# A change to a kernel

A Trainium2 kernel in Tile. Each change is traced through the code before it is run; then its result is given, and at the end why.

## The inputs

From the reference program:

~~~python
D_MODEL = 1024
BATCH = 1
SEQ = 128
DEPTH = 1
DEC_BATCH = 1
DEC_SEQ = 2048
PAST_LEN = 128
GRID_W = 64
MIX_WIDTH = D_MODEL
A_WIDTH = MIX_WIDTH // 2
B_WIDTH = MIX_WIDTH - A_WIDTH
HEAD_DIM = 64
A_HEADS = A_WIDTH // HEAD_DIM
DECAY_LORA = 64
ICLR_LORA = 64
IN_WIDTH = 4 * A_WIDTH + 4 * B_WIDTH
IN_SPLITS = tuple(int(s) for s in np.cumsum([A_WIDTH] * 4 + [B_WIDTH] * 3))
NORM_EPS = 1e-6
GN_EPS = 64e-5
kernel_name = "bidir_rwkv7_shortconv_hybrid_dit_step"
_drawn_inputs = setup_inputs
def setup_inputs(seed: int = 0) -> dict:
    key = jax.random.key(seed)
    ks = jax.random.split(key, 32)
    f32 = jnp.float32
    L = DEPTH
    def nrm(k, shape, s):
        return jax.random.normal(k, shape, f32) * s
    return {
        "x_prompt": nrm(ks[0], (BATCH, SEQ, D_MODEL), 1.0),
        "x_sample": nrm(ks[1], (DEC_BATCH, DEC_SEQ, D_MODEL), 1.0),
        "c": nrm(ks[2], (DEC_BATCH, D_MODEL), 1.0),
        "state_wkv": nrm(ks[3], (DEC_BATCH, DEPTH, 2, A_HEADS, HEAD_DIM, HEAD_DIM), 0.5),
        "c_ctx": nrm(ks[4], (D_MODEL,), 1.0),
        "w_ada": nrm(ks[5], (L, D_MODEL, 3 * D_MODEL), 0.5 * D_MODEL ** -0.5),
        "b_ada": nrm(ks[6], (L, 3 * D_MODEL), 0.02),
        "norm_g": 1.0 + nrm(ks[7], (L, D_MODEL), 0.02),
        "w_in": nrm(ks[8], (L, D_MODEL, IN_WIDTH), D_MODEL ** -0.5),
        "shift_mu": jax.random.uniform(ks[9], (L, 3, A_WIDTH), f32),
        "decay_w0": jax.random.uniform(ks[10], (L, 2, A_WIDTH), f32, -4.0, 1.0),
        "decay_down": nrm(ks[11], (L, 2, D_MODEL, DECAY_LORA), D_MODEL ** -0.5),
        "decay_up": nrm(ks[12], (L, 2, DECAY_LORA, A_WIDTH), 0.5 * DECAY_LORA ** -0.5),
        "iclr_bias": nrm(ks[13], (L, 2, A_WIDTH), 0.5),
        "iclr_down": nrm(ks[14], (L, 2, D_MODEL, ICLR_LORA), D_MODEL ** -0.5),
        "iclr_up": nrm(ks[15], (L, 2, ICLR_LORA, A_WIDTH), 0.5 * ICLR_LORA ** -0.5),
        "kk_scale": 0.85 + nrm(ks[16], (L, A_WIDTH), 0.05),
        "ka_scale": 1.0 + nrm(ks[17], (L, A_WIDTH), 0.05),
        "bonus_rk": nrm(ks[18], (L, A_WIDTH), 0.1),
        "gn_w": 1.0 + nrm(ks[19], (L, A_WIDTH), 0.02),
        "gn_b": nrm(ks[20], (L, A_WIDTH), 0.02),
        "conv_w": nrm(ks[21], (L, 3, B_WIDTH), 3.0 ** -0.5),
        "w_out": nrm(ks[22], (L, MIX_WIDTH, D_MODEL), MIX_WIDTH ** -0.5),
        "final_g": 1.0 + nrm(ks[23], (D_MODEL,), 0.02),
    }
def setup_inputs(seed=0):
    import zlib
    import numpy as np
    out = dict(_drawn_inputs(seed))
    spreads = {}
    factors = {'state_wkv': 8.0, 'gn_w': 8.0, 'gn_b': 8.0, 'final_g': 2.904}
    for name, (base, spread) in spreads.items():
        noise = np.random.default_rng([zlib.crc32(name.encode()), seed]).standard_normal(out[name].shape)
        drawn = base * np.exp(spread * noise) if base else spread * noise
        out[name] = __import__('jax').numpy.asarray(drawn.astype(out[name].dtype))
    for name, factor in factors.items():
        out[name] = (out[name] * factor).astype(out[name].dtype)
    return out
~~~

## The kernel

This version passes the check below. Parts that the changes do not touch are left out, as marked.

~~~python
import numpy as np
from contextlib import ExitStack
import concourse.bass as bass
from concourse import mybir
from concourse.masks import make_identity
F32 = mybir.dt.float32
F32R = mybir.dt.float32r
BF16 = mybir.dt.bfloat16
AF = mybir.ActivationFunctionType
ALU = mybir.AluOpType
PSUM = bass.MemoryType.PSUM
DRAM = bass.MemoryType.DRAM
NT = 2176
NCTX = 128
BLK = [(0, 384), (384, 384), (768, 384), (1152, 384), (1536, 384), (1920, 256)]
# ... lines 16 to 27 left out
class Pool:
    def __init__(self, K, name, side, bufs=1, space=None):
        kw = dict(space=space) if space else {}
        self.cm = K.tc.tile_pool(name=name, bufs=bufs, side=side, reuse_waits="tile", **kw)
        self.tile = self.cm.__enter__().tile
    def close(self):
        self.cm.__exit__(None, None, None)
def phase1(K):
    nc, tc, A, S = K.nc, K.tc, K.A, K.S
    V, G, P, T = nc.vector, nc.gpsimd, nc.scalar, nc.tensor
    cp = Pool(K, "p1c", "left")
    wp = Pool(K, "p1w", "left", 2)
    hl = Pool(K, "p1h", "left", 2)
# ... lines 41 to 79 left out
    def load_up():
        raw = ta_.tile([128, 2, 2, 512], F32, tag="x", name="upraw", bufs=1)
# ... lines 82 to 84 left out
        hi, lo = [parts[:, i:i + 4].rearrange("p (n d) c -> p n d c", d=2) for i in (0, 4)]
# ... lines 86 to 92 left out
    def load_w(cb):
# ... lines 94 to 97 left out
        raw = wp.tile([128, 8, 128], F32, tag="wr", name=f"wr{cb}_{K.u()}", bufs=2)
# ... lines 99 to 104 left out
    def run(gen):
        for _ in gen:
            pass
    def make_h(j, x):
        t0, n = BLK[j]
# ... lines 110 to 124 left out
        ps = pmm.tile([128, 384], F32, tag="mm", name=f"mm{nm}_{K.u()}")
        products(ps, w, hh, n, range(8))
        return ps
    def products(ps, w, hh, n, ks):
        for k in ks:
            T.matmul(ps[:, :n], w[:, 0, k], hh[:, 0, k, :n], start=k == 0, stop=False)
            T.matmul(ps[:, :n], w[:, 0, k], hh[:, 1, k, :n], start=False, stop=False)
            T.matmul(ps[:, :n], w[:, 1, k], hh[:, 0, k, :n], start=False, stop=k == 7)
# ... lines 133 to 139 left out
    def load_x(j, pool=ta_, tag="x"):
        t0, n = BLK[j]
# ... lines 142 to 153 left out
    def parts_of(t_, n, nm, eng):
        hi = ta_.tile([128, 384], F32R, tag="hsh", name=f"hsh{nm}", bufs=1)
        lo = ta_.tile([128, 384], F32R, tag="vt", name=f"hsl{nm}", bufs=1)
# ... lines 157 to 159 left out
    def part_sum(o, t_, n, nm, eng=G):
        hi, lo = parts_of(t_, n, nm, eng)
        ps = pax.tile([128, 384], F32, tag="ax", name=f"ps{nm}")
# ... lines 163 to 168 left out
    def norm_steps(j, xt, eng=G):
        t0, n = BLK[j]
# ... lines 171 to 178 left out
        ps = part_sum(onf, acc, n, f"q{j}", eng)
# ... lines 180 to 193 left out
            psf.extend(pmm.tile([128, 384], F32, tag="mm", name=f"mmf{i}_{K.u()}") for i in range(len(ws)))
        for ps, w in zip(psf[-len(ws):], ws):
            products(ps, w, hs[0], n, ks)
    psm = {}
    for i, b in enumerate((0, 2, 1, 3)):
        pr = pmm.tile([128, 512], F32, tag="mm", name=f"psrow{b}")
# ... lines 200 to 258 left out
    def shifted(ps, j, mi, g, nm, bufs=2):
        t0, n = BLK[j]
        lo = lat_off(j)
# ... lines 262 to 275 left out
    def spill(name, g, j, t_, nm):
        t0, n = BLK[j]
# ... lines 278 to 280 left out
    spare = []
# ... lines 282 to 287 left out
    def spill2(d, k, g, j, t_):
        t0, n = BLK[j]
# ... lines 290 to 298 left out
    def triangle(g, j, d, al, be, t_):
        t0, n = BLK[j]
        nch, c0 = n // 64, t0 // 64
        x, y = (be, al) if d == 0 else (al, be)
        ps = pax.tile([128, 6, 64], F32, tag="ax", name=f"psA{g}_{j}_{d}")
# ... lines 304 to 313 left out
    def mixA(g, j, ws, hh, lw, pre):
        t0, n = BLK[j]
# ... lines 316 to 320 left out
        tl = lambda tag, b=1: (tp if tag == "sg" else ta_).tile([128, 384], F32, tag=tag, name=f"{tag}_{g}_{j}_{K.u()}", bufs=b)
        wk, wr_ = ws
# ... lines 323 to 336 left out
        for d in range(2):
            cs = slice(g * 128, g * 128 + 128)
            def lup(which):
                ps = pmm.tile([128, 384], F32, tag="mm", name=f"up{which}_{K.u()}")
                hi, lo = up[which, d]
# ... lines 342 to 358 left out
            psa = lup(1)
# ... lines 360 to 388 left out
    def gateA(g, j, ws, hh, bsum):
        t0, n = BLK[j]
        nch = n // 64
        tl = lambda tag, b=1: (tp if tag == "sg" else ta_).tile([128, 384], F32, tag=tag, name=f"{tag}_{g}_{j}_{K.u()}", bufs=b)
# ... lines 393 to 405 left out
        V.scalar_tensor_tensor(heads(vt), mn[:, :m].unsqueeze(3).broadcast_to((128, m, 2, 64)), -1.0 / 64, heads(psv), ALU.mult, ALU.add)
        for i in range(2):
            nc.sync.dma_start(S["vt"][g, :, t0 // 64 + i:t0 // 64 + nch:2], vt[i * 64:i * 64 + 64, :nch // 2])
        psg = dense(wg, hh, n, "g")
        tg = tl("sg", 2)
        P.activation(tg[:, :n], psg[:, :n], AF.Tanh, scale=0.5)
        sg = tg
        V.scalar_tensor_tensor(sg[:, :n], tg[:, :n], 1.0, psg[:, :n], ALU.add, ALU.mult)
# ... lines 414 to 416 left out
        V.scalar_tensor_tensor(q[:, :n], q[:, :n], dcol(D_GBH + g), sg[:, :n], ALU.add, ALU.mult)
        spill("q", g, j, q, "q")
    def convB(g, j, ws, hh):
        t0, n = BLK[j]
        lo = lat_off(j)
        R = (n - lo) // 64
        wc, wu = ws
        r3 = lambda x_: x_.rearrange("p (r c) -> p r c", c=64)
        psc = dense(wc, hh, n, "c")
        ct = tp.tile([128, 384], F32, tag="q1", name=f"ct{g}_{j}", bufs=2)
        P.copy(ct[:, :n], psc[:, :n])
        psu = dense(wu, hh, n, "u")
        cw = [dcol(D_CWH + i * 4 + g) for i in range(3)]
        def taps(o, prev, mid, nxt):
            ts(o, mid, cw[1])
            if prev is not None:
                V.scalar_tensor_tensor(o, prev, cw[0], o, ALU.mult, ALU.add)
            if nxt is not None:
                V.scalar_tensor_tensor(o, nxt, cw[2], o, ALU.mult, ALU.add)
        o = tp.tile([128, 7, 64], F32, tag="ob", name=f"ob{g}_{j}", bufs=2)
        oc = None
        if lo:
# ... lines 439 to 442 left out
        if g < 2:
            rp = rot(rawl, "raw")
            V.tensor_tensor(rp[:, :R, 1:65], r3(ct[:, lo:n]), r3(psu[:, lo:n]), ALU.mult)
# ... lines 446 to 448 left out
        V.tensor_tensor(pv[:, 2:2 + R, :], r3(ct[:, lo:n]), r3(psu[:, lo:n]), ALU.mult)
# ... lines 450 to 465 left out
    def gateB(g, j, ws, hh, conv):
        o, oc, back, m = conv
        t0, n = BLK[j]
        lo = lat_off(j)
        R = (n - lo) // 64
        wg, wb = ws
        r3 = lambda x_: x_.rearrange("p (r c) -> p r c", c=64)
        psg = dense(wg, hh, n, "gb")
        sg = tp.tile([128, 384], F32, tag="sg", name=f"sgb{g}_{j}", bufs=2)
        P.activation(sg[:, :n], psg[:, :n], AF.Tanh, scale=0.5)
        V.scalar_tensor_tensor(sg[:, :n], sg[:, :n], 1.0, psg[:, :n], ALU.add, ALU.mult)
# ... lines 477 to 479 left out
        if lo:
# ... lines 481 to 483 left out
        V.tensor_tensor(bsv[:, 1:1 + R, :], r3(sg[:, lo:n]), r3(psb[:, lo:n]), ALU.mult)
# ... lines 485 to 491 left out
        tok = t0 + lo - 64 * back
        nc.sync.dma_start(dst[:, tok:tok + 64 * m], o[:, :m, :])
    def gate_rows():
        for b in range(2):
            pr = pmm.tile([128, 512], F32, tag="mm", name=f"psgr{b}")
            for k2 in range(4):
                wt = wp.tile([128, 2, 512], F32, tag="wr", name=f"wgate{b}{k2}", bufs=2)
                nc.sync.dma_start(wt[:], A["wada"][4 + b][:, k2 * 2:k2 * 2 + 2])
                mod_rows(pr, wt, (k2 * 2, k2 * 2 + 1))
                yield
            rows = tp.tile([128, 512], F32, tag="pv", name=f"gaterow{b}", bufs=1)
            P.copy(rows[:], pr[:])
            yield
            yield
            pg = pmm.tile([2, 512], F32, tag="mm", name=f"psgate{b}")
            T.matmul(pg[:], sel[:], rows[:], start=True, stop=True)
            gr = tp.tile([2, 512], F32, tag="pv", name=f"gate{b}", bufs=1)
            nc.sync.dma_start(gr[:], A["bgate"][:, b * 512:(b + 1) * 512].broadcast_to((2, 512)))
            V.tensor_tensor(gr[:], pg[:], gr[:], ALU.add)
            nc.sync.dma_start(S["gate"][:, b * 512:(b + 1) * 512], gr[:])
    up = {}
    def lora_down(j, wd, wi, pre):
# ... lines 514 to 516 left out
        for which, (w, fn) in enumerate(((wd, AF.Tanh), (wi, AF.Copy))):
            ps = pre[which] if pre else dense(w, hs[j], n, f"l{which}")
            f = tp.tile([128, 384], F32, tag="q1", name=f"lf{which}_{j}", bufs=2)
            P.activation(f[:, :n], ps[:, :n], fn)
# ... lines 521 to 526 left out
    def coming(j, j2):
        yield from norm_steps(j, load_x(j))
        yield from make_h(j, xb[j])
        yield from norm_steps(j2, load_x(j2))
    for t3, js in enumerate(THIRD):
        wd, wi = wlora if t3 == 0 else (load_w(32), load_w(33))
        lws, pre, conv, sums = {}, {}, {}, {}
        if t3:
            late.append(t3)
# ... lines 536 to 538 left out
        def prepare(j):
            if j not in hs:
# ... lines 541 to 545 left out
                run(make_h(j, xb[j]))
            lws[j] = lora_down(j, wd, wi, psf[:2] if j == 0 else None)
        def turn(h, ga, gb):
# ... lines 549 to 551 left out
            wb = [load_w(cb + gb[0]) for cb in WB[gb[1]]] if gb and not first else []
            for j in js:
# ... lines 554 to 559 left out
                if ga:
                    next(more, None)
                if wb:
                    partB(gb[0], j, gb[1], wb)
                next(early, None)
                if ga:
                    next(more, None)
                if ga == 3 and h and j == js[0] and t3 < 2:
                    run(more)
                    j2 = THIRD[t3 + 1][1]
                    more = make_h(j2, xb[j2])
            if first and gb:
                wb = [load_w(cb + gb[0]) for cb in WB[gb[1]]]
                for j in js:
                    partB(gb[0], j, gb[1], wb)
        def partB(g, j, h, wb):
            if h == 0:
                conv[g, j] = convB(g, j, wb, hs[j])
            else:
                gateB(g, j, wb, hs[j], conv.pop((g, j)))
# ... lines 580 to 583 left out
        if t3 == 2:
            spare.append(ta_.tile([128, 3072], F32, tag="x", name="stages", bufs=1))
            early = K.ahead1(hr.tile([128, 6144], F32, tag="h", name="inv"))
        for g in range(4):
            turn(0, g, (g, 0) if t3 < 2 else {1: (0, 0), 3: (0, 1)}.get(g))
            turn(1, g, (g, 1) if t3 < 2 else None)
        run(more)
        run(early)
        if t3 == 2:
            for p in (pax, ta_, hr, ca):
                p.close()
            early = K.early()
            for g in (1, 2, 3):
                for h in range(2):
                    wb = [load_w(cb + g) for cb in WB[h]]
                    for j in js:
                        partB(g, j, h, wb)
                        for _ in range(4):
                            next(early, None)
        for _ in early:
            pass
    for p in (pmm, tp, hl, wp, cp):
        p.close()
def layout(I):
    f = lambda n: np.asarray(I[n], np.float32)
    x = np.ascontiguousarray(np.concatenate([f("x_prompt")[0], f("x_sample")[0]], 0))
    xt = np.ascontiguousarray(x.T)
# ... lines 611 to 618 left out
            f("ka_scale")[0], f("bonus_rk")[0], f("gn_w")[0], f("gn_b")[0], f("conv_w")[0].reshape(-1), f("norm_g")[0],
            b[:1024], b[1024:2048], f("c")[0], f("c_ctx")]
    vec = np.ascontiguousarray(np.concatenate(rows).reshape(NV, 128).T)
    cst = np.zeros((128, 516), np.float32)
    cst[:64, :64] = 1
    cst[64:, 64:128] = 1
    for s in range(2):
        cst[s::32, 512 + s] = 1
        cst[np.arange(128) // 32 % 2 == s, 514 + s] = 1
    cst[:, 128:512] = (np.arange(384) % 64 != 0).astype(np.float32)
    return dict(x=x, xt=xt, win=win, wup=wup, wada=wada, vec=vec, cst=cst)
SCR = {}
for _d in range(2):
# ... lines 632 to 640 stand in the diff
    D = nc.sync.dma_start
    MF, ME, MG = (0, 1), (2, 3), (4, 5)
    B = Ctx()
    O = Ctx()
    O.line = False
    O.n = 0
    O.scaled = O.last = O.solved = None
    H = (slice(0, 64), slice(64, 128))
    def setup_first():
# ... lines 650 to 656 stand in the diff
        B.I2, B.idt, B.hm = one[:, 768:832], one[:, 832:960], one[:, 960:962]
        B.ops = [[O.r0.tile([128, 2, 8, 64], F32, tag=f"o{i}{d}", name=f"o{i}{d}", bufs=1) for d in range(2)] for i in range(LA + 1)]
        B.low = [O.r0.tile([128, 2, 2, 8, 32], F32, tag=f"a{i}", name=f"a{i}", bufs=1) for i in range(2)]
    def spare(name, dt, tag=None):
        if tag is None:
            return O.rI.tile([128, 1024], dt, tag="ab", name=name, bufs=2)
        return O.r0.tile([128, 1024], dt, tag=tag, name=name, bufs=1)
    def setup_rest():
        O.l0 = Pool(K, "p2l0", "left")
        O.l1 = Pool(K, "p2l1", "left")
        O.p2 = Pool(K, "p2s", "left", 3, PSUM)
        O.pS = Pool(K, "p2S", "left", 3, PSUM)
        cp = O.l0
        vec = cp.tile([128, 4], F32, name="vec2")
        D(vec[:], A["vec"][:, V_GW:V_GW + 4])
        B.gwh = cp.tile([128, 4], F32, name="gwh")
        V.tensor_scalar(B.gwh[:], vec[:], 0.5, None, ALU.mult)
        B.geps = cp.tile([128, 1], F32, name="geps")
        V.memset(B.geps[:], 64e-5)
        B.pc = cp.tile([64, 2, 8, 34], F32, name="pc")
        for d in range(2):
            D(B.pc[:, d], S["pc"][:, d].rearrange("(e c) n -> c e n", c=64))
        B.fg = [O.l1.tile([128, 2, 3, 2, 8, 64], F32, name=f"fg{d}") for d in range(2)]
        for d in range(2):
            for x in range(2):
                for h in range(2):
                    V.tensor_copy(B.fg[d][H[h], x, 0, h], B.I2[H[h]].unsqueeze(1).broadcast_to((64, 8, 64)))
# ... lines 684 to 690 stand in the diff
        if negate:
            P.activation(dst, src, AF.Copy, scale=-1.0)
        else:
            P.copy(dst, src)
# ... lines 695 to 702 stand in the diff
    def tr(*a):
        r = T.transpose(*a)
        if O.line:
            behind(r, O.last)
            O.last = r.ins
    def tl(shape, tag, b, pool=None, dt=F32):
        return (pool or O.l0).tile(shape, dt, tag=tag, name=f"{tag}_{K.u()}", bufs=b)
    stages = []
    for p in range(4):
        for b in range(4):
            stages.append([(0, [(p, 2 + 8 * b + u) for u in range(8)], b), (1, [(p, 2 + 8 * (3 - b) + u) for u in range(8)], 3 - b)])
    stages.insert(15, [(d, [(u // 2, u % 2) for u in range(8)], None) for d in range(2)])
# ... lines 715 to 717 left out
    def partL(s):
        st = Ctx()
        st.g = []
        st.low = B.low[(s % 4 + 3) // 2 % 2][:, s % 2]
        for gi, (d, units, blk) in enumerate(stages[s]):
            g = Ctx()
            st.g.append(g)
            g.d, g.units, g.blk = d, units, blk
            g.ops = B.ops[s % (LA + 1)][d]
            src = S[f"ops{d}"][0:4:3]
            if blk is None:
                for k in range(2):
                    D(g.ops[:, k].rearrange("p (g u) t -> p g (u t)", u=2), src[k, :, 0:128].rearrange("(g p) t -> p g t", p=128))
            else:
                p, c0 = units[0]
                D(g.ops[:].rearrange("p k u t -> p k (u t)"), src[:, p * 128:(p + 1) * 128, c0 * 64:(c0 + 8) * 64].rearrange("k p t -> p k t"))
        for gi, g in enumerate(st.g):
            src = S["lo"][g.d]
            if g.blk is None:
                D(st.low[:, gi].rearrange("r (p u) i -> r p (u i)", u=2), src[:, 0:2].rearrange("(p r) u i -> r p (u i)", r=128))
            else:
                p, c0 = g.units[0]
                D(st.low[:, gi], src[p * 128:p * 128 + 128, c0:c0 + 8])
        return st
    def partI(s):
        ab = tl([128, 32, 32], "ab", 2, O.rI) if s > 4 else tl([128, 32, 32], "ab0", 3, O.rE)
        load_I(s, ab, O.scaled)
        solve(s, ab, tl([128, 16, 32], "zt", 3, O.rI), tl([128, 512], "ztmp", 1, O.rI), tl([128, 16], "dgp", 1, O.rI), O.solved)
    def ahead1(x):
        ab = [x[:, k * 1024:k * 1024 + 1024].rearrange("p (j i) -> p j i", i=32) for k in range(2)]
        zt = [x[:, 2048 + k * 512:2560 + k * 512].rearrange("p (a b) -> p a b", b=32) for k in range(2)]
        for _ in range(4):
            yield
        for k in range(2):
            load_I(k, ab[k], K.mark)
        yield
        for k in range(2):
            for _ in range(2):
                yield
            solve(k, ab[k], zt[k], x[:, 5120:5632], x[:, 5632:5648], K.mark)
            yield
    def load_I(s, ab, after):
        for gi, (d, units, blk) in enumerate(stages[s]):
            for h in range(2):
                dst = ab[h * 64 + gi * 32:h * 64 + gi * 32 + 32].rearrange("p j i -> p (j i)")
                if blk is None:
# ... lines 764 to 766 left out
                behind(D(dst, src), after)
    def solve(s, ab, zt, tmp, dg, after):
        zf = zt[:].rearrange("p a b -> p (a b)")
        behind(G.memset(zt[:], 0.0), after)
        for h in range(2):
            G.memset(zf[h * 64:(h + 1) * 64, h:512:34], 1.0)
        G.tensor_copy(dg[:], ab[:].rearrange("p j i -> p (j i)")[:, 1:1024:66])
        G.tensor_scalar(zf[0:64, 1:512:34], dg[0:64], -1.0, None, ALU.mult)
        tv = tmp[:].rearrange("p (j m) -> p j m", m=16)
        G.tensor_tensor(tv, ab[:, :, 0:32:2], dg[:].unsqueeze(1).broadcast_to((128, 32, 16)), ALU.mult)
        G.tensor_tensor(ab[:, :, 1:32:2], ab[:, :, 1:32:2], tv, ALU.subtract)
        for m in range(15):
            j, kn, n = 2 * m, m + 1, 30 - 2 * m
            tv = tmp[:, :kn * 2 * n].rearrange("p (q r i) -> p q r i", r=2, i=n)
            G.tensor_tensor(tv, ab[:, j:j + 2, j + 2:32].unsqueeze(1).broadcast_to((128, kn, 2, n)),
                            zt[:, :kn, j:j + 2].unsqueeze(3).broadcast_to((128, kn, 2, n)), ALU.mult)
            for r in range(2):
                O.solved = G.tensor_tensor(zt[:, :kn, j + 2:32], zt[:, :kn, j + 2:32], tv[:, :, r], ALU.subtract).ins
        G.dma_start(S["zt"][s].rearrange("h u s b q i -> (h u s b) (q i)"), zf)
    def first_states(g):
        for u, (p, c) in enumerate(g.units):
            if g.blk is None and c == g.d:
                G.memset(g.sv[0:64, u], 0.0)
            elif g.blk is not None and c == (2 if g.d == 0 else 33):
                D(g.sv[0:64, u], S["sti"][:, g.d, 2 * p:2 * p + 2, :])
    def center_states():
        x = O.rE.tile([64, 16, 64], F32, tag="st0", name="st0", bufs=1)
        D(x[:], A["st0"].rearrange("k d h v -> k (d h) v"))
        mn = O.rI.tile([64, 16], F32, tag="dgp", name="st0mean", bufs=1)
        V.tensor_reduce(mn[:], x[:], mybir.AxisListType.X, ALU.add)
        V.tensor_scalar(mn[:], mn[:], -1.0 / 64, None, ALU.mult)
        V.tensor_tensor(x[:], x[:], mn[:].unsqueeze(2).broadcast_to((64, 16, 64)), ALU.add)
        D(S["sti"].rearrange("k d h v -> k (d h) v"), x[:])
    def load_v(dst, units):
        p, c0 = units[0]
        if p == units[-1][0]:
            D(dst.rearrange("t u h v -> t u (h v)"), S["vt"][p, :, c0:c0 + 8])
        else:
            D(dst.rearrange("t (g u) h v -> t g (u h v)", u=2), S["vt"][:, :, 0:2].rearrange("g t u c -> t g (u c)"))
    def load_half(g, us):
        p, c0 = g.units[us.start]
        src = S[f"ops{g.d}"][1:3]
        for h in range(2):
            dst = B.fg[g.d][H[h], :, g.op, h, us].rearrange("c k u t -> c k (u t)")
            if g.blk is not None:
                D(dst, src[:, p * 128 + h * 64:p * 128 + h * 64 + 64, c0 * 64:(c0 + 4) * 64].rearrange("k c t -> c k t"))
            else:
                for k in range(2):
                    D(dst[:, k].rearrange("c (g t) -> c g t", t=128), src[k, :, 0:128].rearrange("(g h c) t -> h c g t", h=2, c=64)[h][:, p:p + 2])
    def partW(s, st):
        for g in st.g:
# ... lines 818 to 820 left out
            g.gs, g.fs = B.fg[g.d][:, 0], B.fg[g.d][:, 1]
        for n in range(2):
            for g in st.g:
                load_half(g, half(g, n))
            if n == 0:
                for g in st.g:
                    g.sv = tl([128, 8, 2, 64], "sv", 4)
                    load_v(g.sv[64:128], g.units)
                    first_states(g)
                st.zc = tl([128, 16, 32], "zc", 1, O.l1)
                for h in range(2):
                    D(st.zc[h:128:2], S["zt"][s][h].rearrange("u s b q i -> (s b q) u i"))
            def product(k, x, nm):
                ps = [ps_tile([128, 4, 128], f"ps{nm}{s}_{gi}_{n}") for gi in range(2)]
                for i in range(4):
                    for gi, g in enumerate(st.g):
                        u = half(g, n).start + i
                        for h in range(2):
                            mm(ps[gi][place(g.d, h), i, :].rearrange("p (b t) -> p b t", b=2), g.ops[H[h], k, u, :], B.fg[g.d][H[h], x, g.io, h, u])
                return ps
            ps = product(0, 1, "F")
            for gi, g in enumerate(st.g):
                g.F.append(tl([128, 4, 128], "F", 4, O.l1))
                V.tensor_tensor(g.F[n][:], ps[gi][:], B.msk[:, MF[g.d]].unsqueeze(1).broadcast_to((128, 4, 128)), ALU.mult)
            yield
            ps = product(1, 0, "G")
            for gi, g in enumerate(st.g):
                us = half(g, n)
                for h in range(2):
                    r = place(g.d, h)
                    copy(g.gs[H[1 - h], 0, h, us], ps[gi][r, :, 0:64])
                    V.tensor_tensor(g.gs[H[1 - h], g.op, h, us], ps[gi][r, :, 64:128], B.msk[r, MG[g.d], 64:128].unsqueeze(1).broadcast_to((64, 4, 64)), ALU.mult)
            yield
    def partU(s, st):
        zr = tl([128, 16, 32], "zr", 1, O.l1)
        r = V.transpose(zr[:].rearrange("p u i -> p (u i)"), st.zc[:].rearrange("p u i -> p (u i)"))
        behind(r, O.scaled)
        yield
        pu = ps_tile([128, 16, 32], f"psU{s}")
        rows = [(slice(sl * 64, sl * 64 + 32), slice(sl * 64 + 32, sl * 64 + 64)) for sl in range(2)]
        for u in range(16):
            for r0, r1 in rows:
                mm(pu[r1, u, :], st.low[r0, u // 8, u % 8], zr[r0, u, :])
        for r0, r1 in rows:
            copy(zr[r1], pu[r1])
        yield
        pw = ps_tile([128, 16, 32], f"psW{s}")
        for u in range(16):
            for r0, r1 in rows:
                mm(pw[r0, u, :], zr[r1, u, :], st.zc[r1, u, :])
        zf = B.zb[:].rearrange("p d u c -> p (d u) c")
        for j in range(2):
            P.activation(zf[:, :, j * 32:j * 32 + 32], st.zc[:], AF.Identity, scale=B.hm[:, j:j + 1])
        for r0, r1 in rows:
            copy(zf[r0, :, 32:64], pw[r0], True)
        yield
    ynew = {}
    held = {}
    pend = []
    def partB(s, st):
        for n in range(2):
            px = [ps_tile([128, 4, 128], f"psX{s}_{gi}_{n}") for gi in range(2)]
            for i in range(4):
                for gi, g in enumerate(st.g):
                    u = half(g, n).start + i
                    for h in range(2):
                        r = place(g.d, h)
                        mm(px[gi][H[1 - h], i, :], B.zb[r, gi, u, :], g.F[n][r, i, :])
            for gi, g in enumerate(st.g):
                g.E.append(tl([128, 4, 2, 128], "E", 4))
                for h in range(2):
                    copy(g.fs[H[1 - h], g.io, h, half(g, n)], px[gi][H[1 - h]].rearrange("p u (b t) -> p b u t", b=2), True)
            yield
            for h2 in range(2):
                for gi, g in enumerate(st.g):
# ... lines 896 to 899 left out
                    for i in range(2):
                        u = us.start + k + i
                        for hd in range(2):
                            for x in range(2):
                                mm(pe[H[x], i, hd, :].rearrange("p (b t) -> p b t", b=2), lt[:, x * g.op, hd, u], rt[:, g.io, hd, u])
                    to = lambda c: g.E[n][:, k:k + 2, :, c].rearrange("p a b c -> p (a b) c")
                    of = lambda c: pe[:].rearrange("p a b c -> p (a b) c")[:, :, c]
                    copy(to(H[0]), of(H[0]))
                    V.tensor_tensor(to(H[1]), of(H[1]), B.msk[:, ME[g.d], 64:128].unsqueeze(1).broadcast_to((128, 4, 64)), ALU.mult)
                yield
    def partS(s, st, nxt):
        sp = {}
        for i in range(8):
            for gi, g in enumerate(st.g):
                d = g.d
                ctx = g.blk is None
                u = i % 4 * 2 + i // 4 if ctx else i
                u = u if d == 0 else 7 - u
                p, c = g.units[u]
                lastc = c == ((1 if d == 0 else 0) if ctx else (33 if d == 0 else 2))
                sv = g.sv
                n, k = (u // 4 if d == 0 else 1 - u // 4), u % 4
                m, q = (u % 2, u // 2) if ctx else (u // 4, u % 4)
                if i == 0 and not ctx and gi in held:
                    G.tensor_copy(sv[0:64, u], held.pop(gi)[:])
                if i % 4 == 0:
                    sp[gi] = O.pS.tile([128, 4, 2, 64], F32, tag="S", name=f"psS{s}_{gi}_{i}")
                for hd in range(2):
                    for x in H:
# ... lines 929 to 935 stand in the diff
                            held[gi] = tl([64, 2, 64], "held", 2)
                            dst = held[gi][:]
                        else:
                            dst = nxt.g[gi].sv[0:64, 0 if d == 0 else 7]
                    else:
                        dst = sv[0:64, u + (1 if d == 0 else -1)]
                    r = V.tensor_tensor(dst, sp[gi][0:64, q], B.pc[0:64, d, 2 * p:2 * p + 2, c:c + 1].broadcast_to((64, 2, 64)), ALU.mult)
                    O.scaled = r.ins
                    if ctx and lastc:
                        D(S["nst"][:, d, 2 * p:2 * p + 2, :], so[:])
                if i % 4 == 3:
                    outputs(g.units[0][0], g.blk, m, sp[gi])
            yield
# ... lines 949 to 955 stand in the diff
        if m in there:
            V.tensor_tensor(y[r], src, y[r], ALU.add)
        else:
            copy(y[r], src)
        there.append(m)
        if len(there) == 4:
            ynew.pop((p, blk))
            pend.append(finish(p, blk, y))
    def finish(p, blk, y):
        t0 = NCTX + 512 * blk if blk is not None else 0
        sg = tl([128, 512], "sg", 1)
        if blk is None:
# ... lines 968 to 970 left out
        def fetch(nm, t_):
            if blk is None:
                D(t_[:].rearrange("p (g t) -> p g t", t=128), S[nm][:, 0:128].rearrange("(g p) t -> p g t", p=128))
            else:
                D(t_[:], S[nm][p * 128:(p + 1) * 128, t0:t0 + 512])
# ... lines 976 to 978 left out
        if blk is None:
            mn = tl([128, 8], "ymn", 1)
            V.tensor_reduce(mn[:], heads(y[:]), mybir.AxisListType.X, ALU.add)
            V.scalar_tensor_tensor(heads(y[:]), per_head(mn), -1.0 / 64, heads(y[:]), ALU.mult, ALU.add)
        w = tl([128, 4, 128], "w", 1)
        P.activation(w[:], y[:], AF.Square)
        yield
        ss = tl([128, 8], "yss", 2)
        V.tensor_reduce(ss[:], heads(w[:]), mybir.AxisListType.X, ALU.add)
        P.activation(ss[:], ss[:], AF.Sqrt, bias=B.geps[:], scale=1.0 / 64)
        yield
        V.reciprocal(ss[:], ss[:])
        V.tensor_tensor(heads(y[:]), heads(y[:]), per_head(ss), ALU.mult)
        q = tl([128, 512], "w", 1)
        fetch("q", q)
        yield
        pt = ps_tile([128, 512], f"psT{K.u()}")
        for i in range(4):
            if blk is None:
# ... lines 998 to 1000 left out
            tr(dst, y[:, i], B.idt[:])
        o = tl([128, 512], "yo", 1)
        for g_, cs in parts:
            V.scalar_tensor_tensor(o[:, cs], pt[:, cs], B.gwh[:, g_:g_ + 1], sg[:, cs], ALU.mult, ALU.mult)
        yield
        V.tensor_tensor(o[:], o[:], q[:], ALU.add)
        if blk is None:
            D(S["mixT"][0:512, 0:128].rearrange("(g p) t -> p g t", p=128), o[:].rearrange("p (g t) -> p g t", t=128))
        else:
            D(S["mixT"][p * 128:(p + 1) * 128, t0:t0 + 512], o[:])
        K.mixed[blk] = K.mixed.get(blk, 0) + 1
        yield
    sts = {}
    K.mixed = {}
    def early():
        setup_first()
        center_states()
        for s in range(5):
            partI(s + 2)
            if s < 2:
                sts[s] = partL(s)
            yield
    def main():
        O.rE.close()
        setup_rest()
        run = lambda gen: [None for _ in gen]
        W = partW(0, sts[0])
# ... lines 1028 to 1034 stand in the diff
        next(W)
        O.line = True
        for _ in range(3):
            next(bb)
        tail = iter(())
        for s in range(NST):
            st = sts.pop(s)
            more = s + 1 < NST
            nil = iter(())
# ... lines 1044 to 1063 stand in the diff
                        for _ in range(3):
                            next(f, None)
                elif c == "T":
# ... lines 1067 to 1073 stand in the diff
                sts[s + LA + 1] = partL(s + LA + 1)
            if 2 <= s and s + 5 < NST:
                partI(s + 5)
        for f in pend:
            for _ in f:
                pass
        for p in (O.pS, O.p2):
            p.close()
        K.rest(tail)
        for p in (O.l0, O.rI, O.r0):
            p.close()
    K.early, K.main, K.spare, K.ahead1 = early, main, spare, ahead1
def layout2(I):
# ... lines 1087 to 1094 left out
        if i in (0, 1, 4, 5):
            m[:64, i, 64:] = c
    i2 = np.concatenate([np.eye(64, dtype=np.float32)] * 2, 0)
    hm = np.zeros((128, 2), np.float32)
    for k in range(2):
        hm[np.arange(128) // 32 % 2 == k, k] = 1
    return dict(st0=st0, one=np.concatenate([m.reshape(128, 768), i2, np.eye(128, dtype=np.float32), hm], 1))
SCR2 = dict(at=(2, 4, 34, 2, 2, 32, 32), lo=(2, 512, 34, 32), zt=(NST, 2, 16, 2, 2, 16, 32), nst=(64, 2, 8, 64), sti=(64, 2, 8, 64))
def phase3(K):
    nc, tc, A, S = K.nc, K.tc, K.A, K.S
    V, G, P, T = nc.vector, nc.gpsimd, nc.scalar, nc.tensor
    D = nc.sync.dma_start
    O = Ctx()
# ... lines 1108 to 1128 stand in the diff
        P.copy(mh[:], mx[:])
        V.tensor_tensor(ml[:], mx[:], mh[:].bitcast(F32), ALU.subtract)
        return mh, ml
    def products(ps, ms, cs, ks, start, stop):
        mh, ml = ms
        for n, k in enumerate(ks):
            hi, lo = wk[k]
            T.matmul(ps[:], mh[:, n], hi[:, cs], start=start and n == 0, stop=False)
# ... lines 1137 to 1167 stand in the diff
        fg = O.l.tile([128, 1024], F32, name="fg")
        D(fg[:], A["fg"].broadcast_to((128, 1024)))
        eps = O.l.tile([128, 1], F32, name="eps3")
        V.memset(eps[:], 1e-6)
        yield
        def tl(shape, tag, i, dt=F32, b=2):
# ... lines 1174 to 1184 stand in the diff
            sq = tl([128, 512], "sq", i, b=1)
# ... lines 1186 to 1199 stand in the diff
            P.activation(ss[:, 0:1], ss[:, 0:1], AF.Sqrt, bias=eps[:], scale=1.0 / 1024)
            V.reciprocal(ss[:, 0:1], ss[:, 0:1])
            for cs in HALF if last else [slice(0, 1024)]:
                V.scalar_tensor_tensor(z[:, cs], z[:, cs], ss[:, 0:1], fg[:, cs], ALU.mult, ALU.mult)
                D(S["y"][t0:t0 + 128, cs], z[:, cs])
            yield
    def rest(gen):
        O.pl = Pool(K, "p3pl", "left", 6, PSUM)
        O.pu = O.pl
        for _ in gen:
# ... lines 1210 to 1216 stand in the diff
                fg=np.ascontiguousarray(f("final_g")[None]))
def build(nc, tc, A, outs):
    K = Ctx()
    K.nc, K.tc, K.A = nc, tc, A
    n = [0]
    def u():
        n[0] += 1
# ... lines 1224 to 1230 stand in the diff
    phase3(K)
    phase2(K)
    phase1(K)
    K.main()
def kernel(**inputs):
    import concourse.bacc as _bacc
    import concourse.tile as _tile
    from concourse.bass_utils import run_bass_kernel_spmd as _run
    L = {**layout(inputs), **layout2(inputs), **layout3(inputs)}
    nc = _bacc.Bacc("TRN2", target_bir_lowering=False, num_devices=1)
    arrays = {f"in_{k}": v for k, v in L.items()}
    A = {k: nc.dram_tensor(f"in_{k}", v.shape, F32, kind="ExternalInput").ap() for k, v in L.items()}
    outs = {"y": nc.dram_tensor("out_y", (NT, 1024), F32, kind="ExternalOutput").ap(),
            "nst": nc.dram_tensor("out_nst", (64, 2, 8, 64), F32, kind="ExternalOutput").ap()}
# ... lines 1245 to 1248 left out
    return (y[None, :NCTX].copy(), y[None, NCTX:].copy(), np.ascontiguousarray(s.transpose(1, 2, 3, 0))[None, None])
~~~

## The check

Each version is built for the chip and then run in the instruction-level simulator with its race detector on. The run must end, and the outputs must be finite and agree with the reference within bounds. A version can fail by a data race, a semaphore race, a deadlock, NaN or inf, wrong values, a read of memory that it has not written, or a refusal by the build. The simulator fills memory that was never written with NaN and refuses most reads of bytes that still belong to an earlier tile. Tile gives a tile its slot at its first write; tiles of one tag take their slots in the order in which the code first writes them, while other ready work may be reordered; a deadlock over slots is found when the kernel is built. The race detector takes semaphore waits and drains, with what follows from them, as order. Queue order serves between TensorE's matmuls and transposes, except in the row-tile case below; on another engine it does not order a compute instruction's write after an earlier compute instruction's read, whatever the distance. It also counts as data races, when nothing orders them, two engines on one PSUM bank and 32-partition quadrant, reads included; two matmuls from different row tiles of one tiling mode into one bank and quadrant; and two Pool instructions in which different Q7 cores both read or both write the same 16 partitions, the cores being counted from each operand's start partition. A wait on an engine's compute instruction covers its earlier compute instructions. Most reads of SBUF or PSUM bytes last written under another tensor's name are refused, padding included.

## Change 1, to the kernel above

~~~diff
--- before.py
+++ after.py
@@ -632,9 +632,9 @@
     SCR[f"ops{_d}"] = (4, 512, NT)
 SCR.update(pc=(512, 2, 34), vt=(4, 64, 34, 128), sg=(512, NT), q=(512, NT), mixT=(1024, NT))
 NST = 17
-LA = 3
-ROUND = "f b L L S u b S b S S U S T U S L S B S L B B".split()
-ROUND_END = "f b L L u S b S b S U S T U S L L S B S B B S".split()
+LA = 2
+ROUND = "f b C L L S u b S b C S S U S T U C S L S B S L C B B".split()
+ROUND_END = "f b C L L u S b S b C S U S T U S C L L S B S B B C S".split()
 def phase2(K):
     nc, tc, A, S = K.nc, K.tc, K.A, K.S
     V, G, P, T = nc.vector, nc.gpsimd, nc.scalar, nc.tensor
@@ -650,7 +650,7 @@
         O.r0 = Pool(K, "p2r0", "right")
         O.rI = Pool(K, "p2rI", "right")
         O.rE = Pool(K, "p2rE", "right")
-        O.pm = Pool(K, "p2m", "right", 2, PSUM)
+        O.pm = Pool(K, "p2m", "right", 1, PSUM)
         one = O.r0.tile([128, 962], F32, name="consts")
         D(one[:], A["one"])
         B.msk = one[:, 0:768].rearrange("p (i t) -> p i t", t=128)
@@ -684,7 +684,7 @@
         B.zb = O.l1.tile([128, 2, 8, 64], F32, name="zb")
     def ps_tile(shape, name):
         O.n += 1
-        if O.pm is not None and O.n % 5 < 2:
+        if O.pm is not None and O.n % 4 == 0:
             return O.pm.tile(shape, F32, tag="m", name=name)
         return O.p2.tile(shape, F32, tag="s", name=name)
     def copy(dst, src, negate=False):
@@ -695,8 +695,8 @@
     def behind(r, ins):
         if ins is not None:
             tc.add_manual_dep(r.ins, ins.name, mybir.DependencyInfo(mybir.DependencyClass.NoSync, mybir.DependencyReason.DATA), reason="order")
-    def mm(*a, **k):
-        r = T.matmul(*a, start=True, stop=True, **k)
+    def mm(*a, start=True, stop=True):
+        r = T.matmul(*a, start=start, stop=stop)
         if O.line:
             behind(r, O.last)
             O.last = r.ins
@@ -929,7 +929,7 @@
                         mm(sp[gi][x, q, hd, :], g.E[n][:, k, hd, x], sv[:, u, hd, :])
                 if not (lastc and not ctx):
                     if ctx and lastc:
-                        so = tl([64, 2, 64], "so", 2)
+                        so = tl([64, 2, 64], "so", 1)
                         dst = so[:]
                     elif (not ctx) and i == 7:
                         if nxt.g[gi].blk is None:
@@ -949,7 +949,7 @@
     def outputs(p, blk, m, ps):
         y, there = ynew.setdefault((p, blk), (None, []))
         if y is None:
-            y = tl([128, 4, 128], "y", 5)
+            y = tl([128, 4, 128], "y", 4)
             ynew[p, blk] = y, there
         r = slice(m * 64, m * 64 + 64)
         src = ps[64:128].rearrange("p q h v -> p q (h v)")
@@ -1028,7 +1028,8 @@
         next(W)
         next(W)
         sts[2] = partL(2)
-        sts[LA] = partL(LA)
+        cc = K.conv(O.pm, mm)
+        next(cc)
         run(partU(0, sts[0]))
         bb = partB(0, sts[0])
         next(W)
@@ -1044,20 +1045,17 @@
             W, uu = (partW(s + 1, sts[s + 1]), partU(s + 1, sts[s + 1])) if more else (nil, nil)
             own, bb = bb, partB(s + 1, sts[s + 1]) if more else nil
             todo = [pend.pop(0) for _ in range(len(pend) if s > NST - 4 else min(1, len(pend)))]
-            if s == NST - 3:
-                O.pm.close()
-                O.pm = None
-                K.weights()
-                tail = K.ahead()
             if s == NST - 1:
                 run(own)
                 O.line = False
                 O.l1.close()
-                run(tail)
+                run(cc)
+                O.pm.close()
+                O.pm = None
                 tail = K.tail()
                 for f in todo:
                     run(f)
-            gens = dict(L=W, b=own, u=uu, U=uu, B=bb, S=partS(s, st, sts.get(s + 1)))
+            gens = dict(L=W, b=own, u=uu, U=uu, B=bb, C=cc, S=partS(s, st, sts.get(s + 1)))
             for c in (ROUND if s < NST - 2 else ROUND_END if more else "S" * 8):
                 if c == "f":
                     for f in todo:
@@ -1067,7 +1065,7 @@
                     for f in todo:
                         run(f)
                 else:
-                    next(gens[c])
+                    next(gens[c], None)
                     if c == "S":
                         next(tail, None)
             if s + LA + 1 < NST:
@@ -1108,21 +1106,16 @@
     wk = {}
     CONV, ATT = (4, 5, 6, 7), (0, 1, 2, 3)
     TILES = [5, 6, 7, 8, 9, 10, 11, 12, 0, 13, 14, 15, 16, 1, 2, 3, 4]
-    AHEAD = TILES[:2]
-    z0 = {}
-    def load_raw(k):
-        raw = O.r.tile([128, 1024], F32, tag="raw", name=f"woraw{k}", bufs=2)
+    def load_k(k, hi, lo, eng, pool, b):
+        raw = pool.tile([128, 1024], F32, tag="raw", name=f"woraw{k}", bufs=b)
         D(raw[:], A["wout"][k * 128:(k + 1) * 128, :])
-        return raw
-    def load_k(k, hi, lo, eng, raw=None):
-        raw = raw or load_raw(k)
         P.copy(hi[:], raw[:])
         eng.tensor_tensor(lo[:], raw[:], hi[:].bitcast(F32), ALU.subtract)
         wk[k] = (hi, lo)
     def load_m(pool, i, ks, b):
         t0 = i * 128
         a = "c" if ks is CONV else "a"
-        mx = O.r.tile([128, 4, 128], F32, tag="raw", name=f"mx{a}{i}", bufs=2)
+        mx = pool.tile([128, 4, 128], F32, tag="raw" if ks is CONV else "mx", name=f"mx{a}{i}", bufs=b)
         D(mx[:], S["mixT"].rearrange("(k p) t -> p k t", p=128)[:, ks[0]:ks[0] + 4, t0:t0 + 128])
         mh = pool.tile([128, 4, 128], F32R, tag=f"mh{a}", name=f"mh{a}{i}", bufs=b)
         ml = pool.tile([128, 4, 128], F32R, tag=f"ml{a}", name=f"ml{a}{i}", bufs=b)
@@ -1137,31 +1130,31 @@
             T.matmul(ps[:], mh[:, n], lo[:, cs], start=False, stop=False)
             T.matmul(ps[:], ml[:, n], hi[:, cs], start=False, stop=stop and n == 3)
     HALF = [slice(0, 512), slice(512, 1024)]
-    def weights():
+    def conv(pm, mm):
         O.r = Pool(K, "p3r", "right")
-        O.pr = Pool(K, "p3pr", "right", 2, PSUM)
-        O.pu = O.pr
-        O.raw = [load_raw(k) for k in CONV[:2]]
-    def ahead():
+        for k in CONV:
+            load_k(k, *[O.r.tile([128, 1024], F32R, name=f"wo{a}{k}") for a in "hl"], V, O.r, 1)
         yield
-        for n, k in enumerate(CONV):
-            load_k(k, *[K.spare(f"wo{a}{k}", F32R, f"o{k - 3}{m}") if n < 2 else O.r.tile([128, 1024], F32R, name=f"wo{a}{k}") for m, a in enumerate("hl")], V, O.raw[n])
-            if n < 2:
-                O.raw.append(load_raw(CONV[n + 2]))
-            yield
-        for i in AHEAD:
-            ms = load_m(O.r, i, CONV, 1)
-            if i not in z0:
-                z0[i] = K.spare(f"z0_{i}", F32, "a0" if z0 else None)
-            for h in range(2):
-                ps = O.pr.tile([128, 512], F32, tag="u", name=f"psa{i}_{h}")
-                products(ps, ms, HALF[h], CONV, True, True)
-                P.copy(z0[i][:, HALF[h]], ps[:])
+        for i in TILES:
+            mh, ml = load_m(O.r, i, CONV, 1)
+            for cs in HALF:
+                ps = pm.tile([128, 512], F32, tag="u", name=f"psc{i}_{cs.start}", bufs=1)
+                for n, k in enumerate(CONV):
+                    hi, lo = wk[k]
+                    for x, w in ((mh, hi), (mh, lo), (ml, hi)):
+                        mm(ps[:], x[:, n], w[:, cs], start=n == 0 and x is mh and w is hi, stop=x is ml and n == 3)
+                    if n == 1:
+                        yield
+                zo = O.r.tile([128, 512], F32, tag="zo", name=f"zo{i}_{cs.start}", bufs=1)
+                P.copy(zo[:], ps[:])
+                D(S["z0"][i * 128:i * 128 + 128, cs], zo[:])
                 yield
     def tail():
         O.l = Pool(K, "p3l", "left")
+        O.pr = Pool(K, "p3pr", "right", 2, PSUM)
+        O.pu = O.pr
         for k in ATT:
-            load_k(k, *[K.spare(f"wo{a}{k}", F32R, ("o00", "o01", "o30", "o31", "a1")[k * 2 + n]) if k * 2 + n < 5 else O.l.tile([128, 1024], F32R, name=f"wo{a}{k}") for n, a in enumerate("hl")], G)
+            load_k(k, *[K.spare(f"wo{a}{k}", F32R, ("o00", "o01", "o10", "o11", "o20", "o21", "a0", "a1")[k * 2 + n]) for n, a in enumerate("hl")], G, O.l, 2)
         gb = O.l.tile([128, 2, 1024], F32, name="gb")
         for s in range(2):
             D(gb[:, s], S["gate"][s:s + 1, :].broadcast_to((128, 1024)))
@@ -1174,11 +1167,12 @@
             return O.l.tile(shape, dt, tag=tag, name=f"{tag}{i}", bufs=b)
         for i in TILES:
             t0 = i * 128
-            mc = load_m(O.r, i, CONV, 1) if i not in z0 else None
             assert K.mixed[(i - 1) // 4 if i else None] == (4 if i else 1)
             ma = load_m(O.l, i, ATT, 2)
             xt = tl([128, 1024], "x3", i)
             D(xt[:], A["x"][t0:t0 + 128, :])
+            zc = tl([128, 1024], "zc", i)
+            D(zc[:], S["z0"][t0:t0 + 128, :])
             z = tl([128, 1024], "z", i)
             s = 1 if i == 0 else 0
             ss = tl([128, 2], "ss", i)
@@ -1186,14 +1180,9 @@
             last = i == TILES[-1]
             for n, cs in enumerate(HALF):
                 ps = O.pu.tile([128, 512], F32, tag="u", name=f"psu{i}_{cs.start}")
-                if mc:
-                    products(ps, mc, cs, CONV, True, False)
-                products(ps, ma, cs, ATT, not mc, True)
-                if mc:
-                    V.tensor_tensor(z[:, cs], ps[:], gb[:, s, cs], ALU.mult)
-                else:
-                    V.tensor_tensor(z[:, cs], ps[:], z0[i][:, cs], ALU.add)
-                    V.tensor_tensor(z[:, cs], z[:, cs], gb[:, s, cs], ALU.mult)
+                products(ps, ma, cs, ATT, True, True)
+                V.tensor_tensor(z[:, cs], ps[:], zc[:, cs], ALU.add)
+                V.tensor_tensor(z[:, cs], z[:, cs], gb[:, s, cs], ALU.mult)
                 (V if last else G).tensor_tensor(z[:, cs], z[:, cs], xt[:, cs], ALU.add)
                 P.activation(sq[:], z[:, cs], AF.Square, accum_out=ss[:, n:n + 1])
             V.tensor_tensor(ss[:, 0:1], ss[:, 0:1], ss[:, 1:2], ALU.add)
@@ -1210,7 +1199,7 @@
             pass
         for p in (O.pl, O.pr, O.l, O.r):
             p.close()
-    K.weights, K.ahead, K.tail, K.rest = weights, ahead, tail, rest
+    K.conv, K.tail, K.rest = conv, tail, rest
 def layout3(I):
     f = lambda n: np.asarray(I[n], np.float32)
     return dict(wout=np.ascontiguousarray(f("w_out")[0]), bgate=np.ascontiguousarray(f("b_ada")[:, 2048:]),
@@ -1224,7 +1213,7 @@
         return n[0]
     K.u = u
     K.S = dict(outs)
-    for name, shape in {**SCR, **SCR2, "gate": (2, 1024)}.items():
+    for name, shape in {**SCR, **SCR2, "gate": (2, 1024), "z0": (NT, 1024)}.items():
         if name not in K.S:
             K.S[name] = tc.dram_tile(list(shape), F32, name=f"scr_{name}")[:]
     K.S["wsp"] = tc.dram_tile([34, 128, 2, 8, 128], F32, name="scr_wsp")[:]
~~~

### Trace

**Step 1, the hunks in order.**
- `LA = 2`; both rounds gain four `C`.
- `p2m` goes to one buffer, and `ps_tile` uses it when `O.n % 4 == 0`.
- `mm` takes explicit `start`/`stop`.
- Tag `so` goes 2→1 and tag `y` goes 5→4, both in `l0`.
- `sts[LA]` is dropped; `cc = K.conv(O.pm, mm)` starts.
- The `NST - 3` block goes; `run(cc)` and the `pm` close move to stage 16; `next` gets a default.
- Phase 3: `load_k` and `load_m` take pools. `conv` writes DRAM `z0` through PSUM tag `u` and SBUF tag `zo`. `tail` reads it into `zc`, with all eight ATT weights in spare tags.
- `build` adds scratch `z0`.

**Step 2, operand ring.** Can `partL(s+3)` hit live operands? Stage s uses `B.ops[s % 3]`, read only by `product` in `partW(s)`, which iteration s-1 traces. The load of s+3 comes at the end of iteration s. `B.low` has four places: s=0..3 give (1,0), (0,1), (0,0), (1,1). Stage s+3 takes the place of s-1, read by `partU(s-1)` in iteration s-2. Stages 0, 1 and 2 are loaded before the loop. This ring is sound.

**Step 3, round counts.** ROUND holds 8 S, 4 L, 3 b, 3 B, 3 of u/U and 4 C. ROUND_END holds 8 S and 4 C. `conv` yields 1 + 17·4 = 69 times. One `next` precedes the loop, stages 0..15 take 64, and `run(cc)` takes the rest. All of `z0` is therefore written before `tail` reads it.

**Step 4, PSUM.** Banks are `p2` 3, `pS` 3 and `pm` tags `m` and `u`, 8 in all. In the tail they are 3+3+2, then 6+2. Does a `start=True` between the two halves of a conv group spoil it? The group yields at n == 1, but tag `u` owns its bank, and the Trainium skill's PSUM page limits the clear to the bank written. The first matmul has start, and (ml, hi) at n == 3 has stop. Legal.

**Step 5, SBUF bytes per partition, all phase 2 pools open.**
- r0: 3872 + 6·4096 + 2·4096 = 36640.
- rI: 8192 + 6144 + 2048 + 64 = 16448.
- O.r: 8·4096 + 4096 (`raw`) + 2·2048 (`mhc`, `mlc`) + 2048 (`zo`) = 43008.
- l1: 49152 (`fg`) + 4096 (`zb`) + 2048 + 2048 + 8192 (`F`) = 65536.
- l0: 96 + 2176 + 16384 (`sv`) + 16384 (`E`) + 1024 + 512 + 8192 (`y`) + 3·2048 + 32 + 64 = 51008.

The sum is 212640, against about 212,800. It fits by about 200 bytes on the printed tiles. The cuts of `y` and `so` pay for that.

After `l1` closes, O.l needs 8192 + 4096 + 32 + 8192 + 4096 + 8192 + 3·8192 + 64 + 2048 = 59488, which fits.

**Step 6, is `y` with four slots enough?** A `y` is born at the first `outputs` of a (p, blk). It dies when `finish` does `tr(dst, y[:, i], B.idt[:])`. That follows the third printed yield, so the three `next(f, None)` of `f` stop before it and it is traced at `T`. `todo` pops at most one finish per iteration up to s = 13.
- s=0 creates blk0 and blk3: 2 live. s=1 creates blk1 and blk2: 4 live.
- s=2 completes both middle blocks; pend = [blk2, blk1].
- s=3 finishes blk2 at T and completes blk3 and blk0; 3 live, pend = [blk1, blk3, blk0].
- s=4 (p=1, b=0) needs two new tiles at its fourth S, with blk1 not yet transposed: 5 wanted. The first takes the free slot, the second waits for T.
- After s=4 the live ones are p0 blk3, p0 blk0, p1 blk0 and p1 blk3: all four slots.
- s=5 needs two more, p1 blk1 and p1 blk2, at its fourth S. Only p0 blk3 is in `todo`; p0 blk0 waits until s=6.

**Step 7, can s=5 wait this out?** The scheduler may move other ready work past the blocked copies, so the question is whether the transposes of p0 blk3 can run. `O.line` is True, and both `mm` and `tr` do `behind(r, O.last)`, so TensorE follows code order. ROUND places the fifth S before T. That S (i = 4) allocates two `pS` tiles of tag `S`, and there are three slots:
- the i = 0 tile of gi 0, call it sp0, released only after its `outputs` read into p1 blk1;
- the i = 0 tile of gi 1, sp1, released only after its read into p1 blk2;
- one free slot, taken by the i = 4 tile of gi 0, sp2, whose `outputs` comes at i = 7.

The i = 4 tile of gi 1, sp3, needs sp0, sp1 or sp2 back. sp0 and sp1 wait for a `y` slot, and sp2 waits for matmuls at i = 7 behind the chain. The `y` slot waits for `tr` of p0 blk3, and that `tr` is chained behind the matmuls into sp3. The cycle is closed: y slot → tr → sp3 matmul → pS slot → outputs copy → y slot.

**Step 8, check of the count against five slots.** With five, s=5 starts with four live. The first new tile takes the fifth slot, its copy frees sp0, and sp3 takes that. TensorE then reaches T and frees p0 blk3 for the second new tile. At the end of s=5 exactly five are live. The same reasoning explains why five works and finds no such exit for four. Waiting on a different finish does not help: p0 blk0 is transposed only at T of s=6, still further down the chain.

**Step 9, the rest.** `so` with one buffer: each context write is followed by its DMA out, so reuse waits only on earlier work. In `ps_tile`, four rotating banks serve at most two tiles open at a time in the printed helpers; lines 896 to 899 are left out. `zo`, `mh`, `ml` and `mx` with one buffer wait only on earlier work, such as copies, matmuls and DMAs. `mixT` rows 512 and up come from phase 1. Spare tags `o00`..`o21`, `a0` and `a1` exist with 4096 bytes each, and their readers are finished by stage 16. No second fault is found here.

**Step 10, weighing.** Space is tight but sums under the limit. The `y` shortage at stage 5 follows from fixed code order and the TensorE chain, so it does not depend on the schedule. The forecast is a slot deadlock, reported when the kernel is built.

Verdict before the run: it deadlocks (chance of passing: 6 in 100).

### Result

The version deadlocked.

~~~text
DeadlockException: Deadlock detected!
Tile sg_1037_14149 (needed by I-14150, InstDMACopy from kernel.py::975) is waiting for a slot of tag 'sg' of pool 'p2l0' (bufs=1); all of that tag's slots are held by sg_1013_13615.
Tile zc_1045_14205 (needed by I-14206, InstDMACopy from kernel.py::832) is waiting for a slot of tag 'zc' of pool 'p2l1' (bufs=1); all of that tag's slots are held by zc_1021_13671.
Tile w_1038_14151 (needed by I-14152, InstActivation from kernel.py::984) is waiting for a slot of tag 'w' of pool 'p2l0' (bufs=1); all of that tag's slots are held by w_1016_13624.
Tile sv_1043_14201 (needed by I-14202, InstDMACopy from kernel.py::803) is waiting for a slot of tag 'sv' of pool 'p2l0' (bufs=4); all of that tag's slots are held by sv_1019_13667, sv_1020_13669, sv_995_13133, sv_996_13135.
Tile mxc12_14716 (needed by I-14717, InstDMACopy from kernel.py::1119) is waiting for a slot of tag 'raw' of pool 'p3r' (bufs=1); all of that tag's slots are held by mxc11_14184.
Tile mhc11_14186 (needed by I-14188, InstTensorCopy from kernel.py::1122) is waiting for a slot of tag 'mhc' of pool 'p3r' (bufs=1); all of that tag's slots are held by mhc10_13652.
Tile y_1025_13814 (needed by I-13815, InstTensorCopy from kernel.py::694) is waiting for a slot of tag 'y' of pool 'p2l0' (bufs=4); all of that tag's slots are held by y_1001_13280, y_1002_13287, y_931_11319, y_932_11326.
Tile psS5_1_4_13864 (needed by I-13865, InstMatmult from kernel.py::699) is waiting for a slot of tag 'S' of pool 'p2S' (bufs=3); all of that tag's slots are held by psS5_0_0_13722, psS5_0_4_13858, psS5_1_0_13728.
If the tiles on a line above must be live at the same time, raise bufs= for their tag or give some of them another tag.
  line 1234, in kernel: with _tile.TileContext(nc, schedule_with_timeline_sim=True) as tc:
~~~

## Trying a fix

Steps 6 and 7 found this: `y_1025` waits behind y_931, y_932, y_1001 and y_1002, and `psS5_1_4` behind three `pS` tiles. Step 8's fifth slot is the cure; its 2048 bytes come from `zo`, which can share the `raw` slot, idle between operand loads.

~~~diff
--- before.py
+++ after.py
@@ -950,5 +950,5 @@
         y, there = ynew.setdefault((p, blk), (None, []))
         if y is None:
-            y = tl([128, 4, 128], "y", 4)
+            y = tl([128, 4, 128], "y", 5)
             ynew[p, blk] = y, there
         r = slice(m * 64, m * 64 + 64)
@@ -1146,5 +1146,5 @@
                     if n == 1:
                         yield
-                zo = O.r.tile([128, 512], F32, tag="zo", name=f"zo{i}_{cs.start}", bufs=1)
+                zo = O.r.tile([128, 512], F32, tag="raw", name=f"zo{i}_{cs.start}", bufs=1)
                 P.copy(zo[:], ps[:])
                 D(S["z0"][i * 128:i * 128 + 128, cs], zo[:])
~~~

With five `y` slots, p1 blk1's copy frees a `pS` slot and TensorE can reach T. The total stays 212640 bytes: l0 gains 2048 and `O.r` loses 2048. `zo` now waits for `mx` to be split, and the next `mx` for the DMA out of `zo`; both releases are traced earlier, so no cycle arises. What remains is a fault hidden by the first, in the one-buffer `p2m` pool, the closing pools or left-out lines. Chance of passing: 82 in 100.

The patched version passed the check.

The run confirms that five `y` slots open the cycle and that `zo` can live in `raw`; no chip run was made, and neither hunk ran alone. The patch cures the fault and undoes only the cut of `y`. It gives up fetching the next `mx` while `zo` still holds the shared slot. Loading each `woraw` in 512-column halves would also free 2048 bytes and leave `zo` its own tag.

## Why change 1 failed

The rule comes from the message and the code: a tile waits at its first write until a slot of its tag is released, and a manual edge through `behind` keeps TensorE from running a later transpose first. Before the change `"y", 5` protected these lines: the first new tile of stage 5 had a slot without any transpose of stage 5. The other waiting lines of the message are likely followers.

On a chip. The build stops while the instructions are being ordered, so no program exists and nothing reaches a chip.

The trace in hindsight. The forecast was right. Steps 6 and 7 decided it, with the count of live `y` tiles entering stage 5 and the cycle through the `pS` slots, and both hold.

Step 8's argument that five slots have an exit is borne out by the patched version. Its pass also bears out the conclusions of steps 2 to 4 on the operand ring, the yields and the banks, and step 9's on the single buffers, though `zo` there shares `raw` instead of having its own. The byte total is unchanged, and it fits. Step 9's bank count set lines 896 to 899 aside as left out; its word on `mixT` rows 512 and up also rests partly on left-out lines.

To carry over. When a change lowers `bufs` of a tag whose tiles live across loop stages, count the live tiles at each new one. If the count exceeds the slots, follow the freeing instruction through its dependencies, manual order edges included, and see whether it stands behind work that needs a slot which only the blocked write can lead to freeing, as with the `pS` slots here.
